# A change to a kernel

A Trainium2 kernel in raw Bass. Each change is traced through the code before it is run; then its result is given, and at the end why.

## The inputs

From the reference program:

~~~python
D_MODEL = 2048
BATCH = 1
SEQ = 256
DEPTH = 2
HEAD_DIM = 128
FOX_HEADS = 8
DSA_HEADS = 8
IDX_HEADS = 16
IDX_DIM = 64
IDX_TOPK_MAX = 256
SWA_HEADS = 32
SWA_KV_HEADS = 4
SWA_HEAD_DIM = 64
SWA_WINDOW = 128
Q_BLOCK = 128
DSA_Q_BLOCK = 64
ROPE_THETA = 10000.0
EPS = 1e-6
NEG = -1e30
FOX_W = FOX_HEADS * HEAD_DIM
DSA_W = DSA_HEADS * HEAD_DIM
SWA_W = SWA_HEADS * SWA_HEAD_DIM
SWA_KV_W = SWA_KV_HEADS * SWA_HEAD_DIM
EVEN_SPLITS = [FOX_W, FOX_W, FOX_W, FOX_W, FOX_HEADS,
               DSA_W, DSA_W, DSA_W, DSA_W,
               IDX_HEADS * IDX_DIM, IDX_DIM, IDX_HEADS]
EVEN_IN = sum(EVEN_SPLITS)
ODD_SPLITS = [SWA_W, SWA_KV_W, SWA_KV_W, SWA_W]
ODD_IN = sum(ODD_SPLITS)
N_EVEN = (DEPTH + 1) // 2
N_ODD = DEPTH // 2
kernel_name = "hybrid_fox_dsa_swa_gated"
_drawn_inputs = setup_inputs
def setup_inputs(seed: int = 0) -> dict:
    key = jax.random.key(seed)
    ks = jax.random.split(key, 13)
    nrm = lambda k, shape, s: jax.random.normal(k, shape, jnp.float32) * s
    gain = lambda k, shape: 1.0 + 0.02 * jax.random.normal(k, shape, jnp.float32)
    return {
        "x": nrm(ks[0], (BATCH, SEQ, D_MODEL), 1.0),
        "norm_even": gain(ks[1], (N_EVEN, D_MODEL)),
        "w_in_even": nrm(ks[2], (N_EVEN, D_MODEL, EVEN_IN), D_MODEL ** -0.5),
        "b_f_even": nrm(ks[3], (N_EVEN, FOX_HEADS), 0.1),
        "g_qk_fox": gain(ks[4], (N_EVEN, 2, HEAD_DIM)),
        "g_qk_dsa": gain(ks[5], (N_EVEN, 2, HEAD_DIM)),
        "g_kidx": gain(ks[6], (N_EVEN, IDX_DIM)),
        "w_out_even": nrm(ks[7], (N_EVEN, FOX_W + DSA_W, D_MODEL), (FOX_W + DSA_W) ** -0.5),
        "norm_odd": gain(ks[8], (N_ODD, D_MODEL)),
        "w_in_odd": nrm(ks[9], (N_ODD, D_MODEL, ODD_IN), D_MODEL ** -0.5),
        "g_qk_swa": gain(ks[10], (N_ODD, 2, SWA_HEAD_DIM)),
        "sinks": nrm(ks[11], (N_ODD, SWA_HEADS), 0.5),
        "w_out_odd": nrm(ks[12], (N_ODD, SWA_W, D_MODEL), SWA_W ** -0.5),
    }
def setup_inputs(seed=0):
    import zlib
    import numpy as np
    out = dict(_drawn_inputs(seed))
    spreads = {}
    factors = {'norm_even': 3.835,
     'b_f_even': 4.288,
     'g_qk_fox': 8.0,
     'g_qk_dsa': 8.0,
     'g_kidx': 6.165,
     'norm_odd': 8.0,
     'g_qk_swa': 8.0,
     'sinks': 33.726}
    for name, (base, spread) in spreads.items():
        noise = np.random.default_rng([zlib.crc32(name.encode()), seed]).standard_normal(out[name].shape)
        drawn = base * np.exp(spread * noise) if base else spread * noise
        out[name] = __import__('jax').numpy.asarray(drawn.astype(out[name].dtype))
    for name, factor in factors.items():
        out[name] = (out[name] * factor).astype(out[name].dtype)
    return out
~~~

## The kernel

This version passes the check below. Parts that the changes do not touch are left out, as marked.

~~~python
from contextlib import ExitStack
import concourse.bass as bass
from concourse import mybir
F32 = mybir.dt.float32
F32R = mybir.dt.float32r
ALU = mybir.AluOpType
ACT = mybir.ActivationFunctionType
AX = mybir.AxisListType
P = 128
T = 2
CW = 512
VK = 2
RAW = 4
HL = 4
LEAD = HL - 1
EPS = 1e-6
MASKED = 1e30
TAKEN = -3e38
BESIDE = (([1, 4, 7, 10], [3, 6, 9, 12], [4, 7, 10, 13], [5, 8, 11, 14]),
          ([0, 3, 6, 9], [2, 5, 8, 11], [3, 6, 9, 12], [5, 7, 10, 13]))
AT_END = (([0, 2, 4, 6], [2, 4, 6, 8], [3, 5, 7, 9], [4, 6, 8, 10]),
          ([-1, 2, 5, 8], [1, 4, 7, 10], [2, 5, 8, 11], [4, 7, 10, 12]))
class Steps:
    def __init__(self, eng, sem):
        self.eng, self.sem, self.n, self.base = eng, sem, 0, 0
    def did(self, instruction):
        instruction.then_inc(self.sem, 1)
        self.n += 1
    def settle(self):
        self.eng.wait_ge(self.sem, self.base + self.n)
    def enter(self, turn, per_turn):
        self.base, self.start, self.per = turn * per_turn, self.n, per_turn
    def leave(self, turns):
        assert self.n - self.start == self.per, (self.sem, self.n - self.start)
        self.n, self.base = self.start + self.per * turns, 0
def hybrid_trunk(nc, x, norm_even, w_in_even, b_f_even, g_qk_fox, g_qk_dsa, g_kidx, w_out_even,
                 norm_odd, w_in_odd, g_qk_swa, sinks, w_out_odd, rope, out):
    D = x.shape[2]
    KT = D // P
    OC = D // CW
    V = KT // VK
    EVEN = w_in_even.shape[2]
    H0, HD = 8, 128
    IH, ID = 16, 64
    SH, SKV, SD = 32, 4, 64
    TOPK = x.shape[1] // 4
# ... lines 47 to 49 left out
    IQ = DSA + 4 * FW
    IW = (EVEN - IQ) // 3
    IXW = IH * ID + ID + IH + H0
# ... lines 53 to 59 left out
    NCH = OUT1 + OC
# ... lines 61 to 63 left out
    with ctx:
        def sb(name, shape, dt=F32):
            return ctx.enter_context(nc.sbuf_tensor(name, shape, dt))
        def sem(name):
            return ctx.enter_context(nc.semaphore(name))
# ... lines 69 to 72 left out
        resid = sb("resid", [P, T, D])
        ixT = sb("ixT", [P, 8, T * P])
        bias = sb("bias", [P, 12, 3 * P])
# ... lines 76 to 78 left out
        qk = sb("qk", [P, T, CW])
        sq = sb("sq", [P, T, CW])
        tmp = sb("tmp", [P, T, CW])
        vals = sb("vals", [P, T, CW])
        gate = sb("gate", [P, T, CW])
        qT, kT = sb("qT", [P, 4, T * P]), sb("kT", [P, 4, T * P])
        prob = sb("prob", [P, 2, 2, 3 * P])
        ysb = sb("ysb", [P, 2, T, P])
        kT_now, v_now = sb("kT_now", [P, T * P]), sb("v_now", [P, T, SD])
        ident = sb("ident", [P, P])
        mask = sb("mask", [P, 3 * P])
        norms = sb("norms", [P, 2 * KT])
        small = sb("small", [P, 360])
        col = iter(range(0, 360))
        def cols(n):
            a = [next(col) for _ in range(n)][0]
            return small[:, a:a + n]
        one_c = cols(1)
        ssq = cols(8).rearrange("p (t c) -> p t c", t=T)
        ssum = cols(T)
        var, lnv, r0, na, nb, rinv = (cols(16) for _ in range(6))
        rstd, nrstd = cols(T), cols(T)
        negmax = cols(8).rearrange("p (b a t) -> p b a t", b=2, a=2)
        rowmax = cols(8).rearrange("p (b a t) -> p b a t", b=2, a=2)
        rowsum = cols(8).rearrange("p (b a t) -> p b a t", b=2, a=2)
        esink = cols(8).rearrange("p (b a t) -> p b a t", b=2, a=2)
        sinkdiff = cols(8).rearrange("p (b a t) -> p b a t", b=2, a=2)
        rsum = cols(4).rearrange("p (a t) -> p a t", a=2)
        sink_now = cols(8)
        sinks_b = cols(SH)
        bf_b = cols(H0)
        zf, nzf, azf, mzf, ezf, lzf, logf = (cols(T * H0).rearrange("p (t h) -> p t h", t=T) for _ in range(7))
        cq = cols(T * H0).rearrange("p (t h) -> p t h", t=T)
        top8 = cols(8)
        ssumq = cols(16)
        spare = cols(1)
        tri = ysb[:, :, :, :].rearrange("p b t n -> p (b t n)")[:, 0:2 * P]
        norm_rows = qT[0:2 * KT, 0, 0:P]
        rope_sb = kT[:, :, :].rearrange("p h n -> p (h n)")[:, 0:T * (HD + SD)].rearrange("p (t n) -> p t n", t=T)
        probT = ixT[:, :, :].rearrange("p h n -> p (h n)")[:, 0:2 * 3 * P].rearrange("p (a n) -> p a n", a=2)
        ix = resid[:, :, :].rearrange("p t d -> p (t d)")[:, 0:T * IXW].rearrange("p (t n) -> p t n", t=T)
        score = resid[:, :, :].rearrange("p t d -> p (t d)")[:, T * IXW:T * IXW + 3 * P]
        ikn = resid[:, :, :].rearrange("p t d -> p (t d)")[:, T * IXW + 3 * P:T * IXW + 3 * P + 512].rearrange(
            "p (t a d) -> p t a d", t=T, a=4)
        ikT = kT_now
        gains = qk[:, :, :].rearrange("p t n -> p (t n)")
        lf_b = [vals[:, :, :].rearrange("p t (h n) -> p t h n", h=4), gate[:, :, :].rearrange("p t (h n) -> p t h n", h=4)]
        ps_proj = [ctx.enter_context(nc.psum_tensor(f"ps_proj{i}", [P, CW], F32)) for i in range(4)]
        ps_s = ctx.enter_context(nc.psum_tensor("ps_s", [P, CW], F32))
        ps_t = ctx.enter_context(nc.psum_tensor("ps_t", [P, CW], F32))
        ps_p = ctx.enter_context(nc.psum_tensor("ps_p", [P, CW], F32))
        ps_o = ctx.enter_context(nc.psum_tensor("ps_o", [P, CW], F32))
        x_landed = [sem(f"x_landed{c}") for c in range(4)]
        small_landed, norms_landed = sem("small_landed"), sem("norms_landed")
        resid_landed = sem("resid_landed")
        w_landed = [sem(f"w_landed{i}") for i in range(RAW)]
        out_stored = sem("out_stored")
        hi_ready, lo_ready, visit_done = sem("hi_ready"), sem("lo_ready"), sem("visit_done")
        chunk_read = sem("chunk_read")
        out_added = sem("out_added")
        consts_ready = sem("consts_ready")
        tables_ready = sem("tables_ready")
        norms_flipped, norms_ready = sem("norms_flipped"), sem("norms_ready")
        x_flipped, xhi_ready, xlo_ready = sem("x_flipped"), sem("xhi_ready"), sem("xlo_ready")
        squares_ready = sem("squares_ready")
        var_ready, root_ready = sem("var_ready"), sem("root_ready")
        rstd_ready = sem("rstd_ready")
        qk_read, qk_normed, qk_swapped, qk_ready = sem("qk_read"), sem("qk_normed"), sem("qk_swapped"), sem("qk_ready")
        qk_flipped, qkT_ready = sem("qk_flipped"), sem("qkT_ready")
        vals_ready, sig_ready, gate_ready = sem("vals_ready"), sem("sig_ready"), sem("gate_ready")
        scores_done, max_ready, prob_ready = sem("scores_done"), sem("max_ready"), sem("prob_ready")
        prob_flipped, probT_ready = sem("prob_flipped"), sem("probT_ready")
        pv_done, y_ready, y_flipped, yhi_ready, ylo_ready = (
            sem("pv_done"), sem("y_ready"), sem("y_flipped"), sem("yhi_ready"), sem("ylo_ready"))
        kv_picked, sinks_picked = sem("kv_picked"), sem("sinks_picked")
        ix_swapped, ix_roped, ix_flipped, ixT_ready = sem("ix_swapped"), sem("ix_roped"), sem("ix_flipped"), sem("ixT_ready")
        ik_swapped, ik_read = sem("ik_swapped"), sem("ik_read")
        logits_done, relu_ready, weighed = sem("logits_done"), sem("relu_ready"), sem("weighed")
        gate_abs, gate_soft, logf_ready, lfb_ready = sem("gate_abs"), sem("gate_soft"), sem("logf_ready"), sem("lfb_ready")
        cq_done, cq_ready, ck_done, ck_read = sem("cq_done"), sem("cq_ready"), sem("ck_done"), sem("ck_read")
        dve_did, act_did, pool_did = sem("dve_did"), sem("act_did"), sem("pool_did")
# ... lines 160 to 163 left out
        x_dram = x[0].rearrange("(t p) d -> p t d", p=P)
        out_dram = out[0].rearrange("(t p) d -> p t d", p=P)
        rope_dram = rope.rearrange("(t p) d -> p t d", p=P)
# ... lines 167 to 169 left out
        def landed_count(c, s):
            turns = 2 * c + s // RAW
            if isinstance(c, int) and c < GROUP0:
                return 16 * (turns + 1) + (16 * (turns - 3) if c == 2 else 0)
            return 16 * (turns + 1) + 32
        def event_of(kind, k=0):
            return {"rstd0": 0, "ik": 1, "even": 2 + k, "rstd1": 10, "kv": 11, "odd": 12 + k}[kind]
        block = ctx.enter_context(nc.Block())
# ... lines 178 to 184 stand in the diff
                                    src[:, k:k + VK, bass.ds(first_col, width)]).then_inc(w_landed[s % RAW], 16)
            def ring_free(c, s):
                if not isinstance(c, int) or V * c + s >= RAW:
                    sp.wait_ge(lo_ready, V * c + s - RAW + 1)
# ... lines 189 to 203 left out
            sp.wait_ge(weighed, 9 + 9)
            for c in range(OC):
                sp.dma_start(resid[:, :, c * CW:(c + 1) * CW], x_dram[:, :, c * CW:(c + 1) * CW]).then_inc(resid_landed, 16)
# ... lines 207 to 209 left out
            for s in range(V):
                ring_free(KV, s)
                weights(KV, s, w1, SH * SD)
            with sp.Fori(0, 4) as group:
                for part in range(2):
                    for s in range(V):
                        c = group * 2 + part + SWA0
                        ring_free(c, s)
                        weights(c, s, w1, group * CW + part * (SH * SD + 2 * SKV * SD))
# ... lines 219 to 235 stand in the diff
                        h, l = w_hi[:, s % HL, k, 0:width], w_lo[:, s % HL, k, 0:width]
# ... lines 237 to 242 stand in the diff
                    pe.wait_ge(*free)
                if isinstance(c, int) and c in (0, KV):
                    pe.wait_ge(xlo_ready, (V if c else 0) + s + 1)
# ... lines 246 to 263 stand in the diff
                    pe.wait_ge(qkT_ready, step)
                for b in range(2):
                    for t in range(T):
                        a = b * 2 * P + t * P
                        mm = nc.tensor.transpose(ps_t[:, a:a + P], qk[:, t, (2 * half + b) * P:(2 * half + b + 1) * P],
                                                 ident[:, :])
                mm.then_inc(qk_flipped, 1)
# ... lines 271 to 276 left out
            def scores_odd(n, j, group):
# ... lines 278 to 280 left out
                for a, bank in enumerate((ps_s, ps_t)):
                    r = slice(a * SD, (a + 1) * SD)
                    nc.tensor.matmul(bank[:, 0:P], qT[r, j, 0:P], kT_now[r, 0:P], start=True, stop=True)
                    mm = nc.tensor.matmul(bank[:, P:3 * P], qT[r, j, P:2 * P], kT_now[r, :], start=True, stop=True)
                mm.then_inc(scores_done, 1)
            def flip_prob(n, j, odd):
                pe.wait_ge(prob_ready, n + 1)
                for a in range(2 if odd else 1):
                    bank = (ps_p, ps_s)[a]
                    for b in range(3):
                        mm = nc.tensor.transpose(bank[:, b * P:(b + 1) * P], prob[:, j % 2, a, b * P:(b + 1) * P],
                                                 ident[:, :])
                mm.then_inc(prob_flipped, 1)
# ... lines 294 to 304 left out
            def pv_odd(n, j, group):
# ... lines 306 to 308 left out
                for a in range(2):
# ... lines 310 to 312 left out
                    mm = nc.tensor.matmul(o[1], probT[:, a, 2 * P:3 * P], v_now[:, 1, :], start=False, stop=True)
                mm.then_inc(pv_done, 1)
            def flip_y(n, j):
                pe.wait_ge(y_ready, n + 1)
                for t in range(T):
                    mm = nc.tensor.transpose(ps_o[:, 2 * P + t * P:2 * P + (t + 1) * P], ysb[:, j % 2, t, :], ident[:, :])
                mm.then_inc(y_flipped, 1)
            def attention(h, base, group, odd, stages=BESIDE):
                at = stages[odd]
                for j in range(4):
                    if h == at[3][j]:
                        flip_y(base + j, j)
                for j in range(4):
                    if h == at[2][j]:
                        (pv_odd if odd else pv_even)(base + j, j, group)
                for j in range(4):
                    if h == at[1][j]:
                        flip_prob(base + j, j, odd)
                for j in range(4):
                    if h == at[0][j]:
                        (scores_odd if odd else scores_even)(base + j, j, group)
            def output_stage(layer):
                c0 = OUT1 if layer else OUT0
                base = 16 * layer + 12
                for v, (c, s) in enumerate(OUT_ORDER):
# ... lines 338 to 341 left out
                    if s == 0 and c >= 2:
                        pe.wait_ge(out_added, OC * layer + c - 1)
                    if v == 0:
                        attention(-1, base, 3, layer == 1, AT_END)
                        pe.wait_ge(ylo_ready, base)
                    if s == 6 and c < 2:
                        pe.wait_ge(ylo_ready, base + 2)
                    if s == 7 and c < 2:
                        pe.wait_ge(ylo_ready, base + 4)
                    if layer == 0 and v == 20:
                        flip_x(1, 0)
                    if layer == 0 and v == 23:
                        flip_x(1, 1)
                    if layer == 0 and v == 29:
                        flip_x(1, 2)
                    project(c0 + v // V, v % V, (c0 + c) % 2, y_hi, y_lo, kt=VK * s, first=s == 0, last=s == 7)
# ... lines 358 to 366 stand in the diff
                        flip_x(0, (s + 1) // 2)
                    free = (None, (norms_ready, 1), (chunk_read, 1))[c]
                    chunk_visit(c, s, c % 2, free, chunk_width(c))
            pe.wait_ge(consts_ready, 2)
            for part in range(4):
                for s in range(V):
# ... lines 373 to 380 left out
                    if 5 <= h < 9:
# ... lines 382 to 386 left out
                        for b in range(2):
                            for t in range(T):
                                a = b * 2 * P + t * P
                                mm = nc.tensor.transpose(bank[:, a:a + P], ix[:, t, (2 * i + b) * P:(2 * i + b + 1) * P],
                                                         ident[:, :])
                        mm.then_inc(ix_flipped, 1)
                    if h == 9:
                        pe.wait_ge(ixT_ready, 2)
                        for t in range(T):
                            mm = nc.tensor.transpose(ps_t[:, t * P:(t + 1) * P],
                                                     ikn[:, t, 2:4, :].rearrange("p a d -> p (a d)"), ident[:, :])
                        mm.then_inc(ix_flipped, 1)
                    if 10 <= h < 14:
# ... lines 400 to 404 left out
                        for b in range(2):
# ... lines 406 to 409 left out
                            mm = nc.tensor.matmul(o[:, P:2 * P], lf[:, 1, hh % 4, :], tri[:, 0:P], start=False, stop=True)
                        mm.then_inc(ck_done, 1)
                    if 11 <= h < 19:
# ... lines 413 to 416 left out
                        for a, bank in enumerate((ps_s, ps_p)):
                            r = slice(a * ID, (a + 1) * ID)
                            nc.tensor.matmul(bank[:, 0:P], ixT[r, i, 0:P], ikT[r, 0:P], start=True, stop=True)
                            mm = nc.tensor.matmul(bank[:, P:3 * P], ixT[r, i, P:2 * P], ikT[r, :], start=True, stop=True)
                        mm.then_inc(logits_done, 1)
# ... lines 422 to 462 left out
        def _(act):
            own = Steps(act, act_did)
            def split_hi(c, s, width=CW):
                act.wait_ge(w_landed[s % RAW], landed_count(c, s))
                if not isinstance(c, int) or V * c + s >= HL:
                    act.wait_ge(visit_done, V * c + s - HL + 1)
                nc.scalar.activation(w_hi[:, s % HL, :, 0:width], w_raw[:, s % RAW, :, 0:width], ACT.Copy)\
                    .then_inc(hi_ready, 1)
            def ahead(c, s, next_width=CW):
                if s < V - LEAD:
                    split_hi(c, s + LEAD, chunk_width(c))
                else:
# ... lines 475 to 491 stand in the diff
                    i = nc.scalar.activation(tmp[:, t, :], resid[:, t, c * CW:(c + 1) * CW], ACT.Square,
                                             accum_out=ssq[:, t, c:c + 1])
                i.then_inc(squares_ready, 1)
            def root(e, n):
                act.wait_ge(var_ready, e + 1)
                own.did(nc.scalar.activation(lnv[:, 0:n], var[:, 0:n], ACT.Ln))
                own.settle()
                nc.scalar.activation(r0[:, 0:n], lnv[:, 0:n], ACT.Exp, scale=-0.5).then_inc(root_ready, 1)
            def read_index(c):
                act.wait_ge(visit_done, V * (c + 1))
# ... lines 502 to 508 left out
            def read_qk(c, bank, width, k, settled):
                act.wait_ge(visit_done, (c + 1) * V)
# ... lines 511 to 523 left out
            def read_vals(c, bank, at=0, width=CW):
                act.wait_ge(visit_done, (c + 1) * V)
# ... lines 526 to 529 left out
            def read_gate(c, bank):
                act.wait_ge(visit_done, (c + 1) * V)
# ... lines 532 to 542 left out
            def exp_scores(n, j, odd):
                act.wait_ge(max_ready, n + 1)
                for a in range(2 if odd else 1):
                    for t in range(T):
                        r = (slice(0, P), slice(P, 3 * P))[t]
                        i = nc.scalar.activation(prob[:, j % 2, a, r], prob[:, j % 2, a, r], ACT.Exp,
                                                 bias=negmax[:, j % 2, a, t:t + 1], accum_out=rowsum[:, j % 2, a, t:t + 1])
# ... lines 550 to 560 left out
            def attention(h, base, kt, odd, stages=BESIDE):
                at = stages[odd]
                for j in range(4):
                    if h == at[3][j]:
                        y_hi_part(base + j, kt + j)
                for j in range(4):
                    if h == at[1][j]:
                        move_probT(base + j, j, odd)
                for j in range(4):
                    if h == at[0][j] + 1:
                        exp_scores(base + j, j, odd)
            def output_stage(layer):
                c0 = OUT1 if layer else OUT0
                for v in range(len(OUT_ORDER)):
# ... lines 575 to 581 left out
                        act.wait_ge(sinks_picked, 4)
                    if v < 14:
                        attention(v, 16 * layer + 12, 12, layer == 1, AT_END)
                    if layer == 0:
# ... lines 586 to 616 stand in the diff
                        read_index(c - 1)
            for part in range(4):
                for s in range(V):
                    h = V * part + s
                    ahead(GROUP0 + part, s)
                    if h == 0:
# ... lines 623 to 627 left out
                        nc.scalar.activation(lzf, ezf, ACT.Ln, bias=one_c).then_inc(gate_soft, 1)
# ... lines 629 to 639 left out
                    if 11 <= h < 19:
                        i = h - 11
                        act.wait_ge(logits_done, i + 1)
                        if i >= 2:
                            act.wait_ge(weighed, i - 1)
# ... lines 645 to 682 left out
                            read_vals(c0 + 2, (GROUP0 + 2) % 2)
                own.leave(3)
            output_stage(0)
            for s in range(V):
# ... lines 687 to 692 stand in the diff
                    h = V * part + s
                    ahead(SWA0 + part, s)
                    if h == 0:
                        act.wait_ge(rstd_ready, 2)
                        read_qk(KV, KV % 2, SKV * SD, 8, 4)
                        read_vals(KV, KV % 2, SKV * SD, SKV * SD)
# ... lines 699 to 731 left out
        def _(dve):
            own = Steps(dve, dve_did)
            v_ = nc.vector
            def split_lo(c, s, width=CW):
                dve.wait_ge(hi_ready, V * c + s + 1)
                v_.tensor_tensor(w_lo[:, s % HL, :, 0:width], w_raw[:, s % RAW, :, 0:width],
                                 w_hi[:, s % HL, :, 0:width], ALU.subtract).then_inc(lo_ready, 1)
# ... lines 739 to 754 left out
            def variance(ss, n, count):
                own.settle()
                v_.tensor_scalar(var[:, 0:n], ss, 1.0 / count, EPS, ALU.mult, ALU.add).then_inc(var_ready, 1)
# ... lines 758 to 768 left out
            def stream_rstd(layer):
                dve.wait_ge(squares_ready, OC * (layer + 1))
# ... lines 771 to 773 left out
                v_.tensor_scalar(nrstd, rstd, -1.0, None, ALU.mult).then_inc(rstd_ready, 1)
# ... lines 775 to 782 left out
            def qk_norm(e, nh, dh):
# ... lines 784 to 786 left out
                v_.tensor_tensor(h, h, rinv[:, 0:n].unsqueeze(2).to_broadcast([P, n, dh]), ALU.mult).then_inc(qk_normed, 1)
# ... lines 788 to 791 left out
            def qk_rope(k, nh, dh, twice=False):
                dve.wait_ge(qk_swapped, k + 1)
                own.settle()
                if twice:
                    to = qk[:, :, :].rearrange("p t (h a d) -> p t h a d", a=2, d=dh)
# ... lines 797 to 799 left out
                else:
                    v_.tensor_tensor(heads(qk, nh, dh), heads(tmp, nh, dh), heads(sq, nh, dh), ALU.add).then_inc(qk_ready, 1)
# ... lines 802 to 808 left out
            def shift_scores_even(n, j, slot):
                dve.wait_ge(scores_done, n + 1)
                own.did(v_.tensor_tensor(prob[:, j % 2, 0, :], ps_s[:, 0:3 * P], bias[:, slot, :], ALU.subtract))
                own.settle()
                v_.tensor_reduce(negmax[:, j % 2, 0, 0:1], prob[:, j % 2, 0, 0:P], AX.X, ALU.max, negate=True)
                v_.tensor_reduce(negmax[:, j % 2, 0, 1:2], prob[:, j % 2, 0, P:3 * P], AX.X, ALU.max, negate=True)\
                    .then_inc(max_ready, 1)
            def shift_scores_odd(n, j):
# ... lines 817 to 828 left out
                v_.tensor_scalar(negmax[:, j % 2, :, :], rowmax[:, j % 2, :, :], -1.0, None, ALU.mult).then_inc(max_ready, 1)
# ... lines 830 to 849 left out
            def attention(h, base, slot, kt, odd, stages=BESIDE):
                at = stages[odd]
                for j in range(4):
                    if h == at[3][j]:
                        y_lo_part(base + j, kt + j)
                for j in range(4):
                    if h == at[2][j]:
                        make_y(base + j, j, odd)
                for j in range(4):
                    if h == at[0][j]:
                        if odd:
                            shift_scores_odd(base + j, j)
                        else:
                            shift_scores_even(base + j, j, slot + j)
            def pick_sinks(group):
                v_.tensor_copy(sink_now, sinks_b[:, bass.ds(group * 8, 8)]).then_inc(sinks_picked, 1)
                dve.wait_ge(sinks_picked, group + 1)
            def add_output(layer, c, done):
                dve.wait_ge(visit_done, done)
# ... lines 869 to 874 stand in the diff
            def output_stage(layer):
                c0 = OUT1 if layer else OUT0
                if layer:
                    pick_sinks(3)
                    attention(-1, 28, 8, 12, True, AT_END)
                for v in range(len(OUT_ORDER)):
                    for c, at in enumerate((15, 16, 24)):
                        if v == at:
                            add_output(layer, c, V * c0 + at)
                    if not (layer and v >= len(OUT_ORDER) - LEAD):
                        ahead(c0 + v // V, v % V)
                    if v == 3 - layer:
                        make_gate(3 + 4 * layer, (c0 - 1) % 2)
                    if v < 14:
                        attention(v, 16 * layer + 12, 8, 12, layer == 1, AT_END)
                    if layer == 0:
# ... lines 891 to 898 stand in the diff
                    ahead(c, s, chunk_width(c + 1))
                    if c == 0 and s in (0, 2, 4):
                        x_lo_part(0, s // 2 + 1)
                    if c == 0 and s == 4:
                        stream_rstd(0)
            ik = ix[:, :, IK:IK + ID]
            iw = ix[:, :, IWT:IWT + IH]
            for part in range(4):
                for s in range(V):
                    h = V * part + s
                    ahead(GROUP0 + part, s)
                    if h == 0:
                        dve.wait_ge(chunk_read, 3)
                        dve.wait_ge(consts_ready, 2)
                        dve.wait_ge(tables_ready, 1)
                        dve.wait_ge(small_landed, N_SMALL)
                        own.did(v_.tensor_tensor(ikn[:, :, 0, :], ik, ik, ALU.mult))
# ... lines 916 to 930 left out
                        v_.tensor_tensor(ikn[:, :, 2, :], ikn[:, :, 1, :], tab64_c[:, 1, :, :], ALU.mult).then_inc(ik_read, 1)
# ... lines 932 to 955 left out
                    if h == 4:
                        dve.wait_ge(cq_done, 1)
                        v_.tensor_copy(cq, ps_o[:, 0:2 * H0].rearrange("p (t h) -> p t h", t=T)).then_inc(cq_ready, 1)
# ... lines 959 to 980 left out
                    if 11 <= h < 19:
                        i0 = h - 11
                        dve.wait_ge(relu_ready, i0 + 1)
                        for a in range(2):
                            hh = 2 * i0 + a
                            own.settle()
                            if a == 0 and i0:
                                dve.wait_ge(weighed, i0)
# ... lines 989 to 997 left out
                        i.then_inc(weighed, 1)
# ... lines 999 to 1002 left out
                    if h == 2 * V + 4:
                        qk_cos(1, 4, HD, tab_c[:, 1])
                    if h == 2 * V + 5:
                        qk_rope(1, 4, HD)
                    if h == 19:
                        dve.wait_ge(weighed, 8)
                        own.did(v_.tensor_tensor(score[:, 0:P], score[:, 0:P], mask[:, 0:P], ALU.subtract))
                        v_.tensor_tensor(score[:, 2 * P:3 * P], score[:, 2 * P:3 * P], mask[:, 2 * P:3 * P], ALU.subtract)\
                            .then_inc(weighed, 1)
                        dve.wait_ge(weighed, 9)
                    if 20 <= h < 20 + TOPK // 8:
                        for r in (slice(0, P), slice(P, 3 * P)):
                            own.did(v_.max(top8, score[:, r]))
                            own.settle()
                            i = v_.match_replace(score[:, r], top8, score[:, r], TAKEN)
                            if r.start == 0:
                                own.did(i)
                                own.settle()
                        i.then_inc(weighed, 1)
                        dve.wait_ge(weighed, h - 10)
                    if h == 28:
                        for j in range(4):
                            own.did(v_.tensor_scalar(bias[:, 8 + j, :], score[:, :], TAKEN / 2, MASKED, ALU.is_gt, ALU.mult))
                        own.settle()
                        for j in range(4):
                            own.did(v_.tensor_tensor(bias[:, 8 + j, 0:P], bias[:, 8 + j, 0:P], mask[:, 0:P], ALU.max))
                            i = v_.tensor_tensor(bias[:, 8 + j, 2 * P:3 * P], bias[:, 8 + j, 2 * P:3 * P],
                                                 mask[:, 2 * P:3 * P], ALU.max)
                        i.then_inc(weighed, 1)
            dve.wait_ge(ck_read, 4)
            dve.wait_ge(weighed, 18)
            with dve.Fori(0, 3) as turn:
                own.enter(turn, 20)
                c0 = turn * 4 + GROUP0 + 4
                kind = (turn + 1) >> 1
                for part in range(4):
                    for s in range(V):
                        h = V * part + s
                        ahead(c0 + part, s)
                        if h == 3:
                            make_gate(turn, (GROUP0 + 3) % 2)
                        attention(h, turn * 4, turn * 4, turn * 4, False)
                        for b in range(2):
                            if h == (1 + b) * V + 1 + b:
                                qk_variance(turn * 2 + 2 + b, 4, HD)
                            if h == (1 + b) * V + 2 + b:
                                qk_norm(turn * 2 + event_of("even", 2 + b), 4, HD)
                            if h == (1 + b) * V + 4:
                                qk_cos(turn * 2 + 2 + b, 4, HD, tab_c[:, kind * 2 + b])
                            if h == (1 + b) * V + 6:
                                qk_rope(turn * 2 + 2 + b, 4, HD)
# ... lines 1054 to 1082 left out
            with dve.Fori(0, 3) as turn:
                own.enter(turn, 38)
                c0 = turn * 2 + SWA0 + 2
                for part in range(2):
                    for s in range(V):
                        h = V * part + s
                        ahead(c0 + part, s)
                        if h == 0:
                            pick_sinks(turn)
                        if h == 3:
                            make_gate(turn + 4, 1)
                        attention(h, turn * 4 + 16, 0, turn * 4, True)
                        if h == V + 1:
                            qk_variance(turn + 10, 8, SD)
                        if h == V + 2:
                            qk_norm(turn + event_of("odd", 1), 8, SD)
                        if h == V + 3:
                            qk_cos(turn + 10, 8, SD, tab64_c[:, 2])
                        if h == V + 5:
                            qk_rope(turn + 10, 8, SD)
# ... lines 1103 to 1106 left out
        def _(pool):
# ... lines 1108 to 1111 left out
            g.affine_select(out=ident[:, :], in_=ident[:, :], pattern=[[-1, P]], compare_op=ALU.is_equal, fill=0.0,
                            base=0, channel_multiplier=1).then_inc(consts_ready, 1)
            own.did(g.memset(tri, 1.0))
            own.did(g.memset(mask[:, :], 0.0))
            own.settle()
            g.memset(one_c, 1.0)
            own.did(g.affine_select(out=tri[:, 0:P], in_=tri[:, 0:P], pattern=[[1, P]], compare_op=ALU.is_ge, fill=0.0,
                                    base=0, channel_multiplier=-1))
            for b in (0, 2):
                own.did(g.affine_select(out=mask[:, b * P:(b + 1) * P], in_=mask[:, b * P:(b + 1) * P], pattern=[[-1, P]],
# ... lines 1122 to 1127 stand in the diff
                own.did(g.tensor_scalar(gains[:, at:at + w], gains[:, at:at + w], w ** -0.5, None, ALU.mult))
            own.settle()
            def table(tc, ts, at, dh, rope_at, roped=True, gained=True, signal=None):
                half = dh // 2
                if not roped:
                    own.did(g.tensor_copy(tc, gains[:, at:at + dh].unsqueeze(1).to_broadcast([P, T, dh])))
# ... lines 1134 to 1176 left out
            def swap(k, nh, dh, table):
                pool.wait_ge(qk_normed, k + 1)
                h = dh // 2
                src = qk[:, :, :].rearrange("p t n -> p (t n)")[:, 0:T * nh * dh].rearrange("p (t h d) -> p t h d", t=T, d=dh)
# ... lines 1181 to 1183 left out
                g.tensor_tensor(dst[:, :, :, h:dh], src[:, :, :, 0:h],
                                table[:, :, h:dh].unsqueeze(2).to_broadcast([P, T, nh, h]), ALU.mult).then_inc(qk_swapped, 1)
# ... lines 1186 to 1193 left out
            def pick(group):
# ... lines 1195 to 1200 left out
                g.tensor_copy(v_now[:, :, :], vals[:, :, bass.ds(group * SD, SD)]).then_inc(kv_picked, 1)
# ... lines 1202 to 1234 left out
~~~

## The check

Each version is built for the chip and then run in the instruction-level simulator with its race detector on. The run must end, and the outputs must be finite and agree with the reference within bounds. A version can fail by a data race, a semaphore race, a deadlock, NaN or inf, wrong values, a read of memory that it has not written, or a refusal by the build. The simulator fills memory that was never written with NaN and refuses most reads of bytes that still belong to an earlier tile. The race detector takes semaphore waits and drains, with what follows from them, as order. Queue order serves between TensorE's matmuls and transposes, except in the row-tile case below; on another engine it does not order a compute instruction's write after an earlier compute instruction's read, whatever the distance. It also counts as data races, when nothing orders them, two engines on one PSUM bank and 32-partition quadrant, reads included; two matmuls from different row tiles of one tiling mode into one bank and quadrant; and two Pool instructions in which different Q7 cores both read or both write the same 16 partitions, the cores being counted from each operand's start partition. A wait on an engine's compute instruction covers its earlier compute instructions. Most reads of SBUF or PSUM bytes last written under another tensor's name are refused, padding included.

## Change 1, to the kernel above

~~~diff
--- before.py
+++ after.py
@@ -178,7 +178,9 @@
         @block.sync
         def _(sp):
             def load_x(c):
-                sp.dma_start(resid[:, :, c * CW:(c + 1) * CW], x_dram[:, :, c * CW:(c + 1) * CW]).then_inc(x_landed[c], 16)
+                for a in (0, CW // 2):
+                    r = slice(c * CW + a, c * CW + a + CW // 2)
+                    sp.dma_start(resid[:, :, r], x_dram[:, :, r]).then_inc(x_landed[c], 16)
             def weights(c, s, src, first_col, width=CW, at=0, k_tile=None):
                 k = VK * s if k_tile is None else k_tile
                 return sp.dma_start(w_raw[:, s % RAW, :, at:at + width],
@@ -219,17 +221,21 @@
             for v, (c, s) in enumerate(OUT_ORDER):
                 ring_free(OUT1 + v // V, v % V)
                 weights(OUT1, v % V, wo1, c * CW, k_tile=VK * s)
-            for c in range(OC):
+            for c in range(OC - 1):
                 sp.wait_ge(out_added, OC + c + 1)
                 sp.dma_start(out_dram[:, :, c * CW:(c + 1) * CW], resid[:, :, c * CW:(c + 1) * CW]).then_inc(out_stored, 16)
-            sp.wait_ge(out_stored, 16 * OC)
+            for t in range(T):
+                sp.wait_ge(out_added, 2 * OC + t)
+                sp.dma_start(out_dram[:, t, (OC - 1) * CW:], resid[:, t, (OC - 1) * CW:]).then_inc(out_stored, 16)
+            sp.wait_ge(out_stored, 16 * (OC + 1))
         @block.tensor
         def _(pe):
             def project(c, s, bank, acts_hi, acts_lo, kt=None, width=CW, first=False, last=False):
                 k0 = VK * s if kt is None else kt
                 pe.wait_ge(lo_ready, V * c + s + 1)
-                for k in range(VK):
-                    for t in range(T):
+                ending = V * c + s == V * NCH - 1 if isinstance(c, int) else False
+                for k, t in ([(k, t) for t in range(T) for k in range(VK)] if ending else
+                             [(k, t) for k in range(VK) for t in range(T)]):
                         o = ps_proj[2 * bank + t][:, 0:width]
                         a_hi = acts_hi[:, k0 + k, t * P:(t + 1) * P]
                         a_lo = acts_lo[:, k0 + k, t * P:(t + 1) * P]
@@ -237,6 +243,8 @@
                         nc.tensor.matmul(o, a_hi, h, start=first and k == 0, stop=False)
                         nc.tensor.matmul(o, a_hi, l, start=False, stop=False)
                         mm = nc.tensor.matmul(o, a_lo, h, start=False, stop=last and k == VK - 1)
+                        if ending and (k, t) == (VK - 1, 0):
+                            mm.then_inc(visit_done, 1)
                 mm.then_inc(visit_done, 1)
             def chunk_visit(c, s, bank, free=None, width=CW):
                 if s == 0 and free is not None:
@@ -246,18 +254,19 @@
                 project(c, s, bank, x_hi, x_lo, width=width, first=s == 0, last=s == V - 1)
             def flip_x(layer, c):
                 banks = (ps_s, ps_t) if c % 2 == 0 else (ps_p, ps_o)
-                if layer == 0:
-                    pe.wait_ge(x_landed[c], 16)
-                else:
+                if layer:
                     pe.wait_ge(out_added, c + 1)
                 if c >= 2:
                     pe.wait_ge(xlo_ready, V * layer + 2 * (c - 1))
                 for k in range(4):
+                    if layer == 0 and k % 2 == 0:
+                        pe.wait_ge(x_landed[c], 16 * (k // 2 + 1))
                     for t in range(T):
                         a = (k % 2) * 2 * P + t * P
                         mm = nc.tensor.transpose(banks[k // 2][:, a:a + P],
                                                  resid[:, t, c * CW + k * P:c * CW + (k + 1) * P], ident[:, :])
-                mm.then_inc(x_flipped, 1)
+                    if k % 2:
+                        mm.then_inc(x_flipped, 1)
             def flip_qk(step, half):
                 pe.wait_ge(qk_ready, step // 2 + 1)
                 if not isinstance(step, int) or step >= 1:
@@ -358,9 +367,9 @@
                     if v < 14:
                         attention(v, base, 3, layer == 1, AT_END)
             pe.wait_ge(consts_ready, 1)
-            flip_x(0, 0)
             pe.wait_ge(norms_landed, 2 * 16)
             nc.tensor.transpose(ps_proj[3][:, 0:2 * KT], norm_rows, ident[0:2 * KT, 0:2 * KT]).then_inc(norms_flipped, 1)
+            flip_x(0, 0)
             for c in range(GROUP0):
                 for s in range(V):
                     if c == 0 and s in (1, 3, 5):
@@ -475,17 +484,15 @@
                     split_hi(c + 1, s + LEAD - V, next_width)
             def x_hi_part(layer, c):
                 banks = (ps_s, ps_t) if c % 2 == 0 else (ps_p, ps_o)
-                if layer == 0:
-                    act.wait_ge(x_landed[c], 16)
-                else:
-                    act.wait_ge(out_added, c + 1)
-                act.wait_ge(x_flipped, OC * layer + c + 1)
                 for k in range(4):
                     kt = 4 * c + k
+                    if k % 2 == 0:
+                        act.wait_ge(x_flipped, V * layer + 2 * c + k // 2 + 1)
                     i = nc.scalar.activation(x_hi[:, kt, :], banks[k // 2][:, (k % 2) * 2 * P:(k % 2 + 1) * 2 * P],
                                              ACT.Copy, scale=norms[:, KT * layer + kt:KT * layer + kt + 1])
                     if k % 2:
                         i.then_inc(xhi_ready, 1)
+            def squares(layer, c):
                 if OC * layer + c:
                     act.wait_ge(squares_ready, OC * layer + c)
                 for t in range(T):
@@ -586,31 +593,25 @@
                         for c, at in enumerate((20, 23, 29)):
                             if v == at:
                                 x_hi_part(1, c)
-            flat = qk[:, :, :].rearrange("p t n -> p (t n)")
-            act.preload_act_table_set("natural_log_exp_and_others")
+                                squares(1, c)
             for to, src in ((qT[0:KT, 0, 0:P], norm_even[0].rearrange("(k p) -> k p", p=P)),
                             (qT[KT:2 * KT, 0, 0:P], norm_odd[0].rearrange("(k p) -> k p", p=P))):
                 act.dma_start(to, src).then_inc(norms_landed, 16)
-            for to, src in ((rope_sb, rope_dram),
-                            (flat[:, 0:2 * HD], g_qk_fox.rearrange("a b d -> a (b d)")[0].partition_broadcast(P)),
-                            (flat[:, 2 * HD:4 * HD], g_qk_dsa.rearrange("a b d -> a (b d)")[0].partition_broadcast(P)),
-                            (flat[:, 4 * HD:4 * HD + ID], g_kidx[0].partition_broadcast(P)),
-                            (flat[:, 4 * HD + ID:4 * HD + ID + 2 * SD],
-                             g_qk_swa.rearrange("a b d -> a (b d)")[0].partition_broadcast(P)),
-                            (sinks_b, sinks[0].partition_broadcast(P)),
-                            (bf_b, b_f_even[0].partition_broadcast(P))):
-                act.dma_start(to, src).then_inc(small_landed, 16)
+            act.preload_act_table_set("natural_log_exp_and_others")
             act.wait_ge(norms_flipped, 1)
             nc.scalar.activation(norms[:, :], ps_proj[3][:, 0:2 * KT], ACT.Copy).then_inc(norms_ready, 1)
             act.wait_ge(norms_ready, 1)
+            split_hi(0, 0, IW)
             x_hi_part(0, 0)
-            for s in range(LEAD):
+            for s in range(1, LEAD):
                 split_hi(0, s, IW)
+            squares(0, 0)
             for c in range(GROUP0):
                 for s in range(V):
                     ahead(c, s, chunk_width(c + 1))
                     if c == 0 and s in (0, 2, 4):
                         x_hi_part(0, s // 2 + 1)
+                        squares(0, s // 2 + 1)
                     if c == 0 and s == 4:
                         root(event_of("rstd0"), T)
                     if c >= 1 and s == 0:
@@ -687,6 +688,7 @@
                 ahead(KV, s)
                 if s == 3:
                     x_hi_part(1, 3)
+                    squares(1, 3)
                     root(event_of("rstd1"), T)
             for part in range(2):
                 for s in range(V):
@@ -869,6 +871,9 @@
                 if layer == 0 and c == 0:
                     dve.wait_ge(resid_landed, 16 * OC)
                 for t in range(T):
+                    if (layer, c, t) == (1, OC - 1, 1):
+                        i.then_inc(out_added, 1)
+                        dve.wait_ge(visit_done, done + 1)
                     r = resid[:, t, c * CW:(c + 1) * CW]
                     i = v_.tensor_tensor(r, ps_proj[2 * ((OUT1 if layer else OUT0) + c) % 4 + t][:, :], r, ALU.add)
                 i.then_inc(out_added, 1)
@@ -891,8 +896,9 @@
                         for c, at in enumerate((20, 23, 29)):
                             if v == at:
                                 x_lo_part(1, c)
+            split_lo(0, 0, IW)
             x_lo_part(0, 0)
-            for s in range(LEAD):
+            for s in range(1, LEAD):
                 split_lo(0, s, IW)
             for c in range(GROUP0):
                 for s in range(V):
@@ -1122,6 +1128,15 @@
                                         compare_op=ALU.is_ge, fill=MASKED, base=0, channel_multiplier=1))
             g.affine_select(out=mask[:, P:2 * P], in_=mask[:, P:2 * P], pattern=[[1, P]],
                             compare_op=ALU.is_gt, fill=MASKED, base=0, channel_multiplier=-1).then_inc(consts_ready, 1)
+            for to, src in ((rope_sb, rope_dram),
+                            (gains[:, 0:2 * HD], g_qk_fox.rearrange("a b d -> a (b d)")[0].partition_broadcast(P)),
+                            (gains[:, 2 * HD:4 * HD], g_qk_dsa.rearrange("a b d -> a (b d)")[0].partition_broadcast(P)),
+                            (gains[:, 4 * HD:4 * HD + ID], g_kidx[0].partition_broadcast(P)),
+                            (gains[:, 4 * HD + ID:4 * HD + ID + 2 * SD],
+                             g_qk_swa.rearrange("a b d -> a (b d)")[0].partition_broadcast(P)),
+                            (sinks_b, sinks[0].partition_broadcast(P)),
+                            (bf_b, b_f_even[0].partition_broadcast(P))):
+                pool.dma_start(to, src).then_inc(small_landed, 16)
             pool.wait_ge(small_landed, N_SMALL)
             for at in (0, 2 * HD, 4 * HD + ID):
                 w = HD if at < 4 * HD else SD
~~~

### Trace

1. The diff in order:
- `load_x` becomes two half-width DMAs, each adding 16 to `x_landed[c]`.
- The store of output chunk 3 is split by `t`; waits are `2 * OC + t`, and the final `out_stored` is `16 * (OC + 1)`.
- `project` reorders the last visit (t outer) and adds one more `visit_done`.
- `flip_x` waits on `x_landed[c]` at 16 and then 32, and increments `x_flipped` twice.
- The norms transpose into `ps_proj[3]` moves ahead of `flip_x(0, 0)`.
- `x_hi_part` loses its `x_landed`/`out_added` waits and gets half-counts of `x_flipped`; `squares` is split off and called after it.
- The small loads move from the ACT queue to the Pool queue; `split_hi(0, 0)` and `split_lo(0, 0)` move forward.
- `add_output` signals `out_added` per `t` for the last chunk.

Constants: `KT = 16`, `OC = 4`, `V = 8`, `VK = 2`.

2. Tail on PE. `ending` holds at V*c+s = 8*NCH-1, which is c = OUT1+3, s = 7. The order is (k,t) = (0,0), (1,0), (0,1), (1,1). After (1,0) one `visit_done` gives 8*NCH, and after (1,1) the second gives 8*NCH+1. The two increments sit on different `mm` objects. `start=first and k == 0` and `stop=last and k == VK - 1` depend only on k, so each bank's group keeps its order. `c` inside Fori loops is not an int, so no looped visit gains an increment.

3. Tail on DVE. For (1, 3) the first add, t = 0, follows `dve.wait_ge(visit_done, done)`. At t = 1 the line `i.then_inc(out_added, 1)` falls on the t = 0 add, and then `done + 1` is awaited. If `done` is 8*NCH, that is exactly the second increment; the call for the last chunk is left out. DVE reads `ps_proj[2*b]` while PE writes `ps_proj[2*b+1]`, two different PSUM tensors of 2 KiB, hence two banks.

4. Tail on SP. `out_added` reaches 4 after layer 0, then 5, 6, 7 for c = 0..2, then 8 and 9. Waits `OC + c + 1` are 5, 6, 7 and `2 * OC + t` are 8, 9. Each count has a single producer, DVE, in order. Stores number 3 + 2 = 5, and 16*5 = 80 matches the final wait. Nothing is wrong with the output end.

5. `x_flipped` counts. Each `flip_x` adds two, at k = 1 and k = 3. Chunk c of layer 0 waits 2c+1 and 2c+2: (1,2) for c = 0, (5,6) for c = 2, (7,8) for c = 3. Layer 1 begins at 8+1 = 9 and ends at 16. ACT reading `banks[0]` after the first increment runs beside PE writing `banks[1]`, a different bank. For c >= 2 the reuse of `ps_s` is guarded by `pe.wait_ge(xlo_ready, V * layer + 2 * (c - 1))`. Any wait on `x_flipped` inside `x_lo_part` is left out and cannot be checked.

6. Removed waits in ACT. Does `squares(0, c)` still know that x landed? It follows `x_hi_part(0, c)`, whose last wait is `x_flipped` = 2c+2; PE got there after its `x_landed[c]` wait of 32, the total of both DMAs. So the full chunk has landed for `squares`. In layer 1, PE waits `out_added` before flipping, which carries over to ACT the same way. `squares(0, 3)` runs at s = 4 before `root`, and DVE's `stream_rstd` at s = 4 waits for 4.

7. Now the first half-wait. SP issues, for chunk c:
`for a in (0, CW // 2): ... sp.dma_start(...).then_inc(x_landed[c], 16)`
with no wait between the two. PE does, at k = 0, `pe.wait_ge(x_landed[c], 16)` and transposes columns c*512 to c*512+255, the first DMA's bytes. Can 16 be reached without the first DMA? Each DMA adds 16, as +1 from each of its SDMA engines. The Trainium skill's DMA page says that when two DMAs in flight share a semaphore, a wait for the earlier one's count can pass on the later one's engine completions, and asks for one semaphore per in-flight slot. It also says that completion is not FIFO per issuing engine.

8. Could something separate the two DMAs? They are adjacent in a Python loop on one queue, and the second depends on nothing. Counts such as 9 from the first DMA plus 7 from the second meet the wait at 16, and so does the second DMA alone finishing first. The wait at 32 for k = 2 is sound, but it comes after the transposes for k = 0 and 1. Before the change a single DMA fed `x_landed[c]`, so 16 meant the entire chunk. Elsewhere shared counts are awaited in full: `norms_landed` at 32 for two loads, `small_landed` at `N_SMALL`. The w_landed reuse goes through `ring_free`, which waits for `lo_ready`. The partial wait here has no such line. It is a wait that different increments can meet, and the read of `resid` in the transposes is consequently not ordered after the first DMA's write. This occurs for all four chunks, first in `flip_x(0, 0)`.

9. Remaining places. The norms transpose first: it waits `consts_ready` 1 and `norms_landed` 32 before writing `ps_proj[3]`; chunk 1 uses `ps_proj[2]` and `[3]` only after `(norms_ready, 1)`. ACT issues the norm DMAs before blocking on `norms_flipped`, so no cycle appears.

10. Moved splits. `split_hi(0, 0)` waits only for `w_landed[0]`, with no `visit_done` wait because V*c+s = 0 < HL. `split_lo(0, 0)` waits `hi_ready` 1. Their order among other splits is unchanged, and `ring_free` sees `lo_ready` earlier rather than later. No added deadlock is visible.

11. Pool loads. `gains` is a view of `qk`, the same tensor as the removed `flat`, so names agree; destinations are SBUF and all views printed are F32. `pool.wait_ge(small_landed, N_SMALL)` covers all seven before `g.tensor_scalar`. DVE also waits `N_SMALL` before its index work. The Pool queue's preceding instructions touch `ident`, `mask`, `ysb` and `small` column one, not these targets.

12. Weighing: tail counts, flip counts and moved loads hold on the printed lines. The deciding place is `x_landed[c]` at 16 with two unordered DMAs feeding it. A detector that looks at which increments can satisfy a wait should report it at the first chunk as a semaphore race; the associated data race on `resid` is the next candidate. The remaining doubt is whether the simulator credits same-queue DMAs with ordered increments. The forecast is a failure by semaphore race.

Verdict before the run: it fails with a semaphore race (chance of passing: 14 in 100).

### Result

The version failed with a semaphore race.

~~~text
SemaphoreRace: PE (I-522) waits for semaphore $100 x_landed0 >= 16, which can be met by SP (I-52) (incremented it to 16) and also by SP (I-53) (incremented it to 32): on hardware the wait may pass after either.
~~~

## Why change 1 failed

Another version passed the same check. Against the failing version (the hunks that bear on the fault; 9 others are left out):

~~~diff
--- before.py
+++ after.py
@@ -128,7 +128,7 @@
         ps_t = ctx.enter_context(nc.psum_tensor("ps_t", [P, CW], F32))
         ps_p = ctx.enter_context(nc.psum_tensor("ps_p", [P, CW], F32))
         ps_o = ctx.enter_context(nc.psum_tensor("ps_o", [P, CW], F32))
-        x_landed = [sem(f"x_landed{c}") for c in range(4)]
+        x_landed = [sem(f"x_landed{i}") for i in range(KT // 2)]
         small_landed, norms_landed = sem("small_landed"), sem("norms_landed")
         resid_landed = sem("resid_landed")
         w_landed = [sem(f"w_landed{i}") for i in range(RAW)]
@@ -178,9 +178,9 @@
         @block.sync
         def _(sp):
             def load_x(c):
-                for a in (0, CW // 2):
-                    r = slice(c * CW + a, c * CW + a + CW // 2)
-                    sp.dma_start(resid[:, :, r], x_dram[:, :, r]).then_inc(x_landed[c], 16)
+                for i in (2 * c, 2 * c + 1):
+                    r = slice(i * 2 * P, (i + 1) * 2 * P)
+                    sp.dma_start(resid[:, :, r], x_dram[:, :, r]).then_inc(x_landed[i], 16)
             def weights(c, s, src, first_col, width=CW, at=0, k_tile=None):
                 k = VK * s if k_tile is None else k_tile
                 return sp.dma_start(w_raw[:, s % RAW, :, at:at + width],
@@ -260,7 +260,7 @@
                     pe.wait_ge(xlo_ready, V * layer + 2 * (c - 1))
                 for k in range(4):
                     if layer == 0 and k % 2 == 0:
-                        pe.wait_ge(x_landed[c], 16 * (k // 2 + 1))
+                        pe.wait_ge(x_landed[2 * c + k // 2], 16)
                     for t in range(T):
                         a = (k % 2) * 2 * P + t * P
                         mm = nc.tensor.transpose(banks[k // 2][:, a:a + P],
~~~

The rule comes from the message and the Trainium skill's DMA page: a count that different increments can meet does not say which DMA landed. In the failing `load_x`, the loop `for a in (0, CW // 2)` issues two half-width DMAs from SP with no wait between them, and both do `.then_inc(x_landed[c], 16)`. PE then runs `pe.wait_ge(x_landed[c], 16 * (k // 2 + 1))`. At k = 0 that is 16, taken to mean that columns `c * CW` to `c * CW + CW // 2 - 1` are in `resid`. Either DMA alone can bring 16, and so can a mix such as 9 engine increments from one and 7 from the other. The message names this for `x_landed0`: I-52 or I-53. The wait for 32 at k = 2 is sound but follows the first transposes.

In the kernel before the change, one DMA fed each `x_landed[c]`, so 16 meant the whole chunk.

The repair makes `KT // 2` = 8 semaphores, gives each half its own with `.then_inc(x_landed[i], 16)`, and waits `x_landed[2 * c + k // 2]` for 16. Each count now has one producer, which cures the fault.

A chip could read stale data: the DMA page says completion is not FIFO per issuing engine, and reports stale reads on trn2 from two in-flight DMAs sharing a semaphore. This kernel was not run on a chip.

The trace in hindsight. The forecast was right. Step 7 decided it: it set the two unseparated `sp.dma_start` calls against the k = 0 wait for 16 and cited the shared-semaphore warning; step 8 looked for a line that separates the two and found none.

Recounted: `x_flipped` runs from 1 to 16 over both layers, `out_stored` ends at 16 * 5 = 80, and `out_added` ends at 9.

The result settles step 12's doubt: the checker does not credit two DMAs of one queue with ordered increments. Steps 3 (the `done` value of the last chunk), 5 (the waits in `x_lo_part`) and 11 (`N_SMALL`) rest on left-out lines. Nine hunks of the passing version are not printed, so its pass does not show whether those places stayed as they were.

To carry over. When one load is split into two DMAs that share a semaphore, check every wait below the full sum: unless the second DMA's increments are ordered after that wait or after the first DMA's completion, the partial count names neither half, so either the wait takes the full sum or each half in flight gets its own semaphore.
